# A change to a kernel

A Trainium2 kernel in Tile. Each change is traced through the code before it is run; then its result is given, and at the end why.

## The reference

~~~python
import math
import jax, jax.numpy as jnp
from jax import lax
import numpy as np
D_MODEL = 2048
BATCH = 1
SEQ = 256
DEPTH = 2
N_MIXERS = 2
N_S5 = (DEPTH + 1) // 2
N_CONV = DEPTH // 2
S5_GROUP = 16
S5_GROUPS = D_MODEL // S5_GROUP
S5_STATE = 64
S5_CHUNK = 128
DT_MIN = 1e-3
DT_MAX = 1e-1
CONV_WIDTH = 31
D_FF = ((8 * D_MODEL + 3 * 256 - 1) // (3 * 256)) * 256
ALPHA = (2 * DEPTH) ** 0.25
BETA = (8 * DEPTH) ** -0.25
LN_EPS = 1e-5
N_MOD = 6
kernel_name = 'hybrid_s5_conformer_conv_deepnorm_adaln'
def layer_norm(x, g, b):
    xf = x.astype(jnp.float32)
    mu = jnp.mean(xf, axis=-1, keepdims=True)
    xc = xf - mu
    var = jnp.mean(xc * xc, axis=-1, keepdims=True)
    return (xc * lax.rsqrt(var + LN_EPS) * g.astype(jnp.float32) + b.astype(jnp.float32)).astype(x.dtype)
def _ssm_combine(e1, e2):
    a1, b1 = e1
    a2, b2 = e2
    return a1 * a2, a2 * b1 + b2
def s5_mixer(u, lam_re, lam_im, log_dt, b_re, b_im, c_re, c_im, d_skip, w_glu):
    f32 = jnp.float32
    bsz, seq, d = u.shape
    lam = lax.complex(lam_re.astype(f32), lam_im.astype(f32))
    dt = jnp.exp(log_dt.astype(f32))[:, None]
    a_bar = jnp.exp(lam * dt)
    b_mat = lax.complex(b_re.astype(f32), b_im.astype(f32))
    b_bar = ((a_bar - 1.0) / lam)[..., None] * b_mat
    c_mat = lax.complex(c_re.astype(f32), c_im.astype(f32))
    steps = jnp.arange(1, S5_CHUNK + 1, dtype=f32)[:, None, None]
    a_pow = jnp.exp(lam * dt * steps)
    a_elems = jnp.broadcast_to(a_bar, (bsz, S5_CHUNK, S5_GROUPS, S5_STATE))
    n_chunks = seq // S5_CHUNK
    u_chunks = u.astype(f32).reshape(bsz, n_chunks, S5_CHUNK, S5_GROUPS, S5_GROUP)
    u_chunks = jnp.transpose(u_chunks, (1, 0, 2, 3, 4))
    def chunk_step(h0, u_c):
        bu = jnp.einsum('btgi,gpi->btgp', u_c.astype(jnp.complex64), b_bar)
        _, h_local = lax.associative_scan(_ssm_combine, (a_elems, bu), axis=1)
        h = h_local + a_pow[None] * h0[:, None]
        y_c = jnp.real(jnp.einsum('btgp,gip->btgi', h, c_mat))
        return h[:, -1], y_c
    h_init = jnp.zeros((bsz, S5_GROUPS, S5_STATE), jnp.complex64)
    _, y = lax.scan(chunk_step, h_init, u_chunks)
    y = jnp.transpose(y, (1, 0, 2, 3, 4)).reshape(bsz, seq, d)
    y = jax.nn.gelu(y + d_skip.astype(f32) * u.astype(f32)).astype(u.dtype)
    vg = y @ w_glu
    return vg[..., :d] * jax.nn.sigmoid(vg[..., d:])
def conv_mixer(u, w_pw1, w_dw, b_dw, g_norm, b_norm, w_pw2):
    d = u.shape[-1]
    ab = u @ w_pw1
    v = ab[..., :d] * jax.nn.sigmoid(ab[..., d:])
    v = lax.conv_general_dilated(
        v, w_dw[:, None, :], window_strides=(1,),
        padding=((CONV_WIDTH - 1, 0),),
        dimension_numbers=('NWC', 'WIO', 'NWC'),
        feature_group_count=d) + b_dw
    v = layer_norm(v, g_norm, b_norm)
    return jax.nn.silu(v) @ w_pw2
def swiglu_ffn(u, w_gu, w_down):
    gu = u @ w_gu
    g, v = jnp.split(gu, 2, axis=-1)
    return (jax.nn.silu(g) * v) @ w_down
def setup_inputs(seed: int = 0) -> dict:
    key = jax.random.key(seed)
    ks = jax.random.split(key, 24)
    f32 = jnp.float32
    D, G, P, I, F, W = D_MODEL, S5_GROUPS, S5_STATE, S5_GROUP, D_FF, CONV_WIDTH
    nrm = lambda k, shape, s: jax.random.normal(k, shape, f32) * s
    n_idx = jnp.arange(P, dtype=f32)
    return {
        'x': nrm(ks[0], (BATCH, SEQ, D), 1.0),
        'c': nrm(ks[1], (BATCH, D), 1.0),
        'ada_w': nrm(ks[2], (DEPTH, D, N_MOD * D), 0.1 * D ** -0.5),
        'ada_b': nrm(ks[3], (DEPTH, N_MOD * D), 0.01),
        'ln_g': 1.0 + nrm(ks[4], (DEPTH, 2, D), 0.01),
        'ln_b': nrm(ks[5], (DEPTH, 2, D), 0.01),
        's5_lam_re': -0.5 + nrm(ks[6], (N_S5, G, P), 0.01),
        's5_lam_im': math.pi * n_idx + nrm(ks[7], (N_S5, G, P), 0.01),
        's5_log_dt': jax.random.uniform(ks[8], (N_S5, G), f32, math.log(DT_MIN), math.log(DT_MAX)),
        's5_b_re': nrm(ks[9], (N_S5, G, P, I), (2 * I) ** -0.5),
        's5_b_im': nrm(ks[10], (N_S5, G, P, I), (2 * I) ** -0.5),
        's5_c_re': nrm(ks[11], (N_S5, G, I, P), (2 * P) ** -0.5),
        's5_c_im': nrm(ks[12], (N_S5, G, I, P), (2 * P) ** -0.5),
        's5_d': nrm(ks[13], (N_S5, D), 1.0),
        's5_w_glu': nrm(ks[14], (N_S5, D, 2 * D), BETA * D ** -0.5),
        'cv_w_pw1': nrm(ks[15], (N_CONV, D, 2 * D), D ** -0.5),
        'cv_w_dw': nrm(ks[16], (N_CONV, W, D), W ** -0.5),
        'cv_b_dw': nrm(ks[17], (N_CONV, D), 0.01),
        'cv_norm_g': 1.0 + nrm(ks[18], (N_CONV, D), 0.01),
        'cv_norm_b': nrm(ks[19], (N_CONV, D), 0.01),
        'cv_w_pw2': nrm(ks[20], (N_CONV, D, D), BETA * D ** -0.5),
        'ffn_w_gu': nrm(ks[21], (DEPTH, D, 2 * F), D ** -0.5),
        'ffn_w_down': nrm(ks[22], (DEPTH, F, D), BETA * F ** -0.5),
    }
def reference(x, c, ada_w, ada_b, ln_g, ln_b, s5_lam_re, s5_lam_im, s5_log_dt, s5_b_re, s5_b_im,
              s5_c_re, s5_c_im, s5_d, s5_w_glu, cv_w_pw1, cv_w_dw, cv_b_dw, cv_norm_g, cv_norm_b,
              cv_w_pw2, ffn_w_gu, ffn_w_down):
    c_act = jax.nn.silu(c)
    for i in range(DEPTH):
        mod = c_act @ ada_w[i] + ada_b[i]
        sh_m, sc_m, gt_m, sh_f, sc_f, gt_f = [m[:, None, :] for m in jnp.split(mod, N_MOD, axis=-1)]
        j = i // N_MIXERS
        h = x * (1.0 + sc_m) + sh_m
        if i % N_MIXERS == 0:
            y = s5_mixer(h, s5_lam_re[j], s5_lam_im[j], s5_log_dt[j], s5_b_re[j], s5_b_im[j],
                         s5_c_re[j], s5_c_im[j], s5_d[j], s5_w_glu[j])
        else:
            y = conv_mixer(h, cv_w_pw1[j], cv_w_dw[j], cv_b_dw[j], cv_norm_g[j], cv_norm_b[j], cv_w_pw2[j])
        x = layer_norm(ALPHA * x + (1.0 + gt_m) * y, ln_g[i, 0], ln_b[i, 0])
        h = x * (1.0 + sc_f) + sh_f
        y = swiglu_ffn(h, ffn_w_gu[i], ffn_w_down[i])
        x = layer_norm(ALPHA * x + (1.0 + gt_f) * y, ln_g[i, 1], ln_b[i, 1])
    return x
_drawn_inputs = setup_inputs
def setup_inputs(seed=0):
    import zlib
    import numpy as np
    out = dict(_drawn_inputs(seed))
    spreads = {}
    factors = {'ada_b': 6.92,
     'ln_g': 2.769,
     'ln_b': 2.701,
     's5_lam_re': 64.0,
     's5_lam_im': 64.0,
     's5_log_dt': 64.0,
     's5_b_re': 64.0,
     's5_b_im': 64.0,
     's5_c_re': 64.0,
     's5_c_im': 64.0,
     'cv_b_dw': 8.0,
     'cv_norm_g': 64.0,
     'cv_norm_b': 64.0}
    for name, (base, spread) in spreads.items():
        noise = np.random.default_rng([zlib.crc32(name.encode()), seed]).standard_normal(out[name].shape)
        drawn = base * np.exp(spread * noise) if base else spread * noise
        out[name] = __import__('jax').numpy.asarray(drawn.astype(out[name].dtype))
    for name, factor in factors.items():
        out[name] = (out[name] * factor).astype(out[name].dtype)
    return out
~~~

## The kernel

This version passes the check below. Parts that the changes do not touch are left out, as marked.

~~~python
import math
from contextlib import ExitStack
import numpy as np
import concourse.bass as bass
import concourse.tile as tile
from concourse import mybir
from concourse.masks import make_identity
from concourse._compat import with_exitstack
F32 = mybir.dt.float32
F32R = mybir.dt.float32r
I32 = mybir.dt.int32
AF = mybir.ActivationFunctionType
ALU = mybir.AluOpType
ADD, SUB, MUL = ALU.add, ALU.subtract, ALU.mult
PSUM = bass.MemoryType.PSUM
P = 128
D = 2048
NCH = D // P
SEQ = 256
# ... lines 20 to 30 left out
GELU_C = 2.0 * math.sqrt(2.0 / math.pi)
def _pi_pieces(bits, count):
    rest, pieces = math.pi / 2, []
    for _ in range(count):
        e = math.floor(math.log2(rest))
        q = 2.0 ** (e - bits + 1)
        p = math.floor(rest / q) * q
# ... lines 38 to 41 left out
class Ops:
# ... lines 43 to 82 left out
    def sincos(self, s_out, c_out, x):
        sh = x.shape
        m, kf, r, z, sp, cp = (self.tmp(sh) for _ in range(6))
        self.ts(m, x, 2.0 / math.pi, MUL, MAGIC, ADD)
# ... lines 87 to 124 left out
class S5:
    def __init__(self, tc, const, ident, psum, psum_tag, psum2):
# ... lines 127 to 130 left out
        self.keep = self.keep_ctx.enter_context(tc.tile_pool(name="s5keep", bufs=1))
# ... lines 132 to 137 left out
    def start_work(self):
        w = self.work = self.work_ctx.enter_context(self.tc.tile_pool(name="s5work", bufs=1, side="right", reuse_waits="tile"))
# ... lines 140 to 178 left out
    def turn_mats(self):
        nc, cm = self.nc, self.cm
        for q, n in enumerate(self.nat):
            src = n.rearrange("p (a i) -> p a i", i=GI) if q == 0 else n.rearrange("p (i a) -> p i a", i=GI)
            for h in range(4):
# ... lines 184 to 188 left out
                for r in range(2):
                    nc.scalar.activation(
                        out=cm[:, 2 * q + r, :, 4 * h:4 * h + 4].rearrange("p j i -> p i j"), in_=bv[:, r],
                        func=AF.Copy, scale=-1.0 if q == 1 and r == 1 else 1.0)
                yield
    def prep(self, pp):
# ... lines 195 to 210 left out
        t1, t2, am1, rec = (v.tmp(sh) for _ in range(4))
# ... lines 212 to 215 left out
        v.tt(t1, lr, lr, MUL)
        v.tt(t2, li, li, MUL)
        v.tt(t1, t1, t2, ADD)
        nc.vector.reciprocal(out=rec, in_=t1)
        v.tt(t1, am1, lr, MUL)
        v.tt(t2, ai, li, MUL)
        v.tt(t1, t1, t2, ADD)
        v.tt(cfr, t1, rec, MUL)
        v.tt(t1, ai, lr, MUL)
        v.tt(t2, am1, li, MUL)
        v.tt(t1, t1, t2, SUB)
        v.tt(cfi, t1, rec, MUL)
# ... lines 228 to 304 left out
    def weights(self, ct):
# ... lines 306 to 313 left out
        for par in range(2):
            ps = slice(64 * par, 64 * par + 64)
            nc.scalar.copy(out=mc[ps, 0:4, :, par], in_=qc[ps, :, 4 * k:4 * k + 4])
            nc.scalar.activation(out=mc[ps, 4:6, :, par], in_=qc[ps, 0:3:2, 4 * k:4 * k + 4], func=AF.Copy, scale=-1.0)
# ... lines 318 to 403 left out
):
    nc = tc.nc
    const = ctx.enter_context(tc.tile_pool(name="const", bufs=1))
    rawp = ctx.enter_context(tc.tile_pool(name="raw", bufs=4))
    accp = ctx.enter_context(tc.tile_pool(name="acc", bufs=4, space=PSUM))
    auxp = ctx.enter_context(tc.tile_pool(name="aux", bufs=3, space=PSUM))
    tp = ctx.enter_context(tc.tile_pool(name="tmp", bufs=2))
# ... lines 411 to 420 left out
        at = 0
# ... lines 422 to 438 left out
    s5_pp = s5_prep.enter_context(tc.tile_pool(name="s5prep", bufs=1, side="right"))
# ... lines 440 to 446 left out
    X = const.tile([P, NCH, SEQ], F32, name="X")
    c_act = const.tile([P, NCH], F32, name="c_act")
    nc.scalar.activation(out=c_act, in_=c_col, func=AF.Sigmoid)
    nc.vector.tensor_tensor(out=c_act, in0=c_act, in1=c_col, op=MUL)
    c_rep = const.tile([P, NCH, 32], F32, name="c_rep")
    nc.vector.tensor_copy(out=c_rep, in_=bc(c_act, 2, 32))
    mod = [const.tile([P, 6, NCH], F32, name=f"mod{i}") for i in range(2)]
    def load_unit(src, k0, kn, segs):
        r = rawp.tile([P, 4, 512], F32, tag="raw", name="raw")
        at = 0
# ... lines 457 to 477 left out
    def ada_block(layer, j, q):
        acc = auxp.tile([P, 512], F32, tag="ada", name="ada", bufs=1)
# ... lines 480 to 495 left out
    class AdaQueue:
        def __init__(self, parts):
            self.todo = [(l, j, b, k) for l, j, b in parts for k in range(NCH if b == 0 else NCH // 2)]
            self.credit = 0.0
            self.rate = 0.0
            self.hold = False
        def tick(self):
            self.credit = min(self.credit + self.rate, 1.5)
            while self.credit >= 1.0 and not self.hold:
# ... lines 505 to 510 left out
        def step(self):
# ... lines 512 to 519 left out
            if k == 0:
                self.acc = sp_ada.tile([P, D], F32, tag="adaacc", name="adaacc")
# ... lines 522 to 528 left out
            if kk < NCH - 1:
                return
            h = 32 * nb
            def total():
                ps = auxp.tile([P, 512], F32, tag="ada", name="adar", bufs=1)
# ... lines 534 to 548 left out
    def queue_behind(instructions):
        st = ExitStack()
        for i in instructions:
            st.enter_context(tc.issue_after(i.ins))
# ... lines 553 to 561 left out
    class Stats:
# ... lines 563 to 574 left out
        def add(self, i, z):
            sq = self.sp.tile([P, 2, SEQ], F32, tag="lnsq", name="lnsq", bufs=2)
            act = nc.scalar.activation(out=sq, in_=z, func=AF.Square)
# ... lines 578 to 591 left out
        def finish(self):
# ... lines 593 to 606 left out
            nc.scalar.activation(out=t, in_=b[:, 0:64], func=AF.Square, scale=math.sqrt(0.5) / D)
# ... lines 608 to 629 left out
    def gemm(wsrc, k0, kch, segs, xhi, xlo, wp, feed=None, ahead=None, banks=((0, 1), (2, 3)), before=None):
        acc = [accp.tile([P, 2, SEQ], F32, tag="acc", name="acc") for _ in range(2)]
        units = list(range(0, kch, 4))
        for u, u0 in enumerate(units):
            kn = min(4, kch - u0)
            if not feed:
                later.tick()
                ada.tick()
# ... lines 638 to 685 left out
    def fold(name, g, b, sc1, sh):
        hg, hb = const2.tile([P, NCH], F32, name=name + "g"), const2.tile([P, NCH], F32, name=name + "b")
# ... lines 688 to 691 left out
    def scaled(name, v, f):
        t = const2.tile([P, NCH], F32, name=name)
        nc.vector.tensor_scalar(out=t, in0=v, scalar1=f, scalar2=None, op0=MUL)
        return t
    def affine(out_, in_, g, b):
        return nc.scalar.activation(out=out_, in_=in_, func=AF.Identity, scale=g, bias=b)
    class Entry:
        def __init__(self, sp, stats, hi, lo, hg, hb, xg, xb):
            self.sp, self.stats, self.hg, self.hb, self.xg, self.xb = sp, stats, hg, hb, xg, xb
            self.hi, self.lo = (t[:, 0:NCH * EW].rearrange("p (k n) -> p k n", n=EW) for t in (hi, lo))
# ... lines 702 to 723 left out
        def panel(self, wsrc, segs, ahead, wp):
            sp = self.sp
            acc = [accp.tile([P, 2, SEQ], F32, tag="acc", name="acc").rearrange("p a b -> p (a b)") for _ in range(2)]
            acc += [aux("acc"), auxp.tile([P, 512], F32, tag="ada", name="acc", bufs=1)]
# ... lines 728 to 754 left out
    def entry_gated(a, b, sp):
        s = sp.tile([P, SEQ], F32, tag="h0", name="h0", bufs=1)
        nc.vector.tensor_scalar(out=b[0], in0=b[0], scalar1=b[1], scalar2=None, op0=SUB)
        nc.scalar.activation(out=s, in_=b[0], func=AF.Sigmoid)
# ... lines 759 to 775 left out
    def gated(wsrc, off, width, sp, entry=None, **kw):
# ... lines 777 to 782 left out
        acc = gemm(wsrc, 0, NCH, segs, xhh, xhl, banks=((0, 2), (1, 3)), **kw)
        t = sp.tile([P, 2, SEQ], F32, tag="sg", name="sg", bufs=2)
        for i, ab in enumerate(acc):
            nc.scalar.activation(out=t[:, i], in_=ab[:, 1], func=AF.Sigmoid)
# ... lines 787 to 790 left out
    class Output:
# ... lines 792 to 794 left out
        def start(self):
            raw = sp_ada.tile([P, D], F32, tag="adaacc", name="lngb")[0:6]
# ... lines 797 to 801 left out
            for i in range(0, 6, 2):
                later.put(1 + i // 2, lambda i=i: self.scale(i, "hf"))
                later.put(1 + i // 2, lambda i=i: self.scale(i + 1, "hf"))
# ... lines 805 to 816 left out
        def scale(self, i, tag):
# ... lines 818 to 821 left out
        def bank(self, t, q):
            if (t, q) not in self.banks:
                if (t, q) == (0, 1):
                    b = auxp.tile([P, 512], F32, tag="ada", name="out", bufs=1)
# ... lines 826 to 838 left out
        def finish(self, stats):
            sp, s, (z, sq) = self.sp, stats.s, stats.tail
            self.scale(6, "sg")
            self.scale(7, "sg")
# ... lines 843 to 860 left out
                eng.tensor_copy(out=ms[:, :, 3 * r:3 * r + 3:2], in_=bc(h, 2, 2))
            v.ts(m, b[:, 0:2], 1.0 / D, MUL)
            v.stt(t, m, 0.5, m, MUL, MUL)
            v.stt(hv, b[:, 2:4], 0.5 / D, t, MUL, SUB)
            v.ts(m, m, -1.0, MUL)
            hi_lo_hi(nc.gpsimd, 0, m)
            inverse_std(v, y, hv, t)
            v.stt(t, hv, 2.0, y, MUL, MUL)
            hi_lo_hi(nc.vector, 1, t)
            for t in range(2):
                nc.tensor.transpose(b[0:6, (1 + t) * P:(2 + t) * P], ms[:, t], ident)
            rows = sp.tile([6, SEQ], F32R, tag="lnrows", name="lnrows", bufs=1)
            v.e.tensor_copy(out=rows, in_=b[0:6, P:P + SEQ])
            ov = out[0].rearrange("(c two) d -> two c d", two=2)
            for n in range(8):
                t, q = n % 2, n // 2
                if n == 2:
                    self.turn(6, (1,))
                    self.turn(7, (1,))
                bk, o = self.bank(t, q), self.o[:, n]
                nc.tensor.matmul(bk, rows[:, t * HALF:(t + 1) * HALF], self.gb[:, 512 * q:512 * q + 512], start=False, stop=True)
                if n % 2:
                    v.ts(o, bk, y[:, t:t + 1], MUL)
                else:
                    nc.scalar.mul(o, bk, y[:, t:t + 1])
                nc.sync.dma_start(ov[t][:, 512 * q:512 * q + 512], o)
    def ffn(layer, gt, stats, wp, sp, fp, entry, ahead=None, output=None, follow=None):
        f0, out = 0, None
        for part, nf in enumerate((24, 20)):
            fh = fp.tile([P, 24, SEQ], F32R, tag="fh", name=f"fh{layer}{part}")
            fl = fp.tile([P, 24, SEQ], F32R, tag="fl", name=f"fl{layer}{part}")
            for f in range(0, nf, 2):
                if f0 + f == 0:
                    vs = entry.panel(ffn_w_gu[layer], gu_cols(0), gu_cols(2), wp)
                    for i in range(2):
                        (g, cg, _), (v, cv, t) = vs[i], vs[2 + i]
                        s = sp.tile([P, SEQ], F32, tag="h0", name="h0", bufs=1)
                        nc.vector.tensor_scalar(out=g, in0=g, scalar1=cg, scalar2=None, op0=SUB)
                        nc.scalar.activation(out=s, in_=g, func=AF.Sigmoid)
                        nc.vector.tensor_tensor(out=g, in0=g, in1=s, op=MUL)
                        nc.vector.scalar_tensor_tensor(out=v, in0=v, scalar=cv, in1=g, op0=SUB, op1=MUL)
                    split(t, fh[:, f:f + 2], fl[:, f:f + 2])
                    ada.credit = -3.0
                    continue
                acc = gemm(ffn_w_gu[layer], 0, NCH, gu_cols(f0 + f), xhh, xhl, wp, banks=((0, 2), (1, 3)))
                t = sp.tile([P, 2, SEQ], F32, tag="sg", name="fsg", bufs=2)
                for i, gv in enumerate(acc):
                    nc.scalar.activation(out=t[:, i], in_=gv[:, 0], func=AF.Sigmoid)
                    nc.vector.tensor_tensor(out=t[:, i], in0=gv[:, 0], in1=t[:, i], op=MUL)
                    nc.vector.tensor_tensor(out=t[:, i], in0=gv[:, 1], in1=t[:, i], op=MUL)
                split(t, fh[:, f:f + 2], fl[:, f:f + 2])
            ada.finish(layer, 5)
            for q in range(4):
                ada.hold = part == 1 and q == 3
                if ada.hold and output:
                    output.start()
                if ada.hold and follow:
                    out = follow()
                ys = gemm(ffn_w_down[layer], f0, nf, [(512 * q, 512)], chunks(fh), chunks(fl), wp,
                          ahead=ahead if part == 1 and q == 3 else None)
                ada.hold = False
                for i in range(2):
                    residual(ys[i], gt, 4 * q + 2 * i, stats if part == 1 else None)
                    if part == 1 and q == 3 and follow:
                        out.split(6 + i)
            f0 += nf
        return out
    hh_all, hl_all = (const.tile([P, NCH * EW], F32R, name=n) for n in ("hh", "hl"))
    hh, hl = (t[:, 0:NCH * SEQ].rearrange("p (k t) -> p k t", t=SEQ) for t in (hh_all, hl_all))
    xhh, xhl = chunks(hh), chunks(hl)
    parts = [(j, q) for q in range(4) for j in (0, 1)] + [(2, q) for q in range(4)] + [(3, 0), (3, 1)]
    block = None
    def ada_turn():
        nonlocal block
        if block and block[1] == 4:
            next(block[0], None)
            block = None
    def ada_units(n):
        nonlocal block
        for _ in range(n):
# ... lines 941 to 947 stand in the diff
            block[1] += 1
    for i, _ in enumerate(s5.turn_mats()):
        if i > 3:
            ada_units(1)
    s5.prep(s5_pp)
    for _ in s5.matrices(0, nc.vector):
        pass
    s5.quarter(0)
    s5_prep.close()
    s5.start_work()
    w = s5.work
    def load_x(q):
        for t in range(2):
            nc.sync.dma_start(
                X.rearrange("c k (t p) -> c k t p", t=2)[:, 4 * q:4 * q + 4, t],
                x[0].rearrange("(c two) (k p) -> two c k p", two=2, p=P)[t][:, 4 * q:4 * q + 4])
    load_x(0)
    ada_units(4)
    vec = columns("vec", [rows_of(v) for v in (s5_d, cv_b_dw, cv_norm_g, cv_norm_b)])
    d_col, cb_col, cg_col, cnb_col = (vec[:, 16 * i:16 * i + 16] for i in range(4))
    plan = [4] + [2, 3] * 8
    hmod = s5.keep.tile([P, 2, 2, NCH], F32, name="hmod")
    def half_mod(q):
        while len(parts) > 12 - 2 * q or block and len(parts) == 12 - 2 * q and block[1] < 4:
            ada_units(1)
        ada_turn()
        s4 = slice(4 * q, 4 * q + 4)
        b = aux("hmod")
        for h in range(2):
            nc.tensor.matmul(b[:, 8 * h:8 * h + 8], s5.sel[:, 2 * h:2 * h + 2].rearrange("p a t b -> p (a t b)"), mod[0][:, 0:2, s4], start=h == 0, stop=h == 1)
        nc.scalar.copy(out=hmod[:, :, :, s4], in_=b[:, 0:16].rearrange("p (h j k) -> p h j k", h=2, j=2))
    def inputs(ct):
        b = aux("xt")
        xc = X[:, ct].rearrange("c (t p) -> c t p", t=2)
        for t in range(2):
            nc.tensor.transpose(b[:, t * P:(t + 1) * P], xc[:, t], ident)
        for h in range(2):
            for i in range(4):
                o, a = 64 * h + 32 * (i // 2), 32 * i
                nc.tensor.matmul(b[a:a + 32, (2 + h) * P:(3 + h) * P], xc[:, i % 2, o:o + 32], ident, start=True, stop=True)
        if ct % 4 == 0:
            half_mod(ct // 4)
        u = w.tile([P, SEQ], F32, tag="u", name="u", bufs=3)
        uh = w.tile([P, 2, HALF], F32, tag="uh", name="uh", bufs=2)
        for h in range(2):
            affine(uh[:, h], b[:, (2 + h) * P:(3 + h) * P], hmod[:, h, 1, ct:ct + 1], hmod[:, h, 0, ct:ct + 1])
        affine(u, b[:, :SEQ], mod[0][:, 1, ct:ct + 1], mod[0][:, 0, ct:ct + 1])
# ... lines 995 to 1009 stand in the diff
    extra = s5.matrices(1, nc.gpsimd)
    tabs, held, coming = {}, None, None
    mctx = ExitStack()
    def start_dense():
        nonlocal const2, wp
        const2 = ctx.enter_context(tc.tile_pool(name="const2", bufs=1, reuse_waits="tile"))
        wp = mctx.enter_context(tc.tile_pool(name="w", bufs=2, reuse_waits="tile"))
        for u in range(2):
# ... lines 1018 to 1024 stand in the diff
                    load_x(ct // 4 + 1)
                s5.weights(ct + 1)
                ada_units(plan[ct + 1] > 0)
                tabs[ct + 1] = s5.tables(ct + 1)
            if held:
                y = s5.read_out(*held)
            if ct + 1 < NCH:
                u, uh = inputs(ct + 1)
                ada_units(plan[ct + 1] > 1)
                coming = ct + 1, u, s5.drive(ct + 1, uh)
                ada_units(plan[ct + 1] - 2)
            else:
                if ct + 1 == NCH:
                    s5.keep_ctx.close()
                    start_dense()
            turns = list(gelu(*held[:2], y)) if held else []
            def between():
                if turns:
                    turns.pop(0)()
            if 0 <= ct < NCH:
                held = ct, now[1], *s5.scan(ct, now[2], tabs.pop(ct), between)
                if ct % 4 == 3 and ct < 11:
                    extra = s5.matrices(ct // 4 + 2, nc.gpsimd)
                next(extra, None)
                if ct % 4 == 1 and ct < 12:
                    s5.quarter(ct // 4 + 1)
            while turns:
                between()
    def s5_end():
        y = s5.read_out(*held)
        for fn in gelu(*held[:2], y):
            fn()
        s5.work_ctx.close()
    ada = AdaQueue([(0, 3, 2), (0, 4, 0), (0, 5, 0)] + [(1, j, 0) for j in range(6)])
    def load_vectors():
        nonlocal row_of, fold32
        ab = rows_in("adab1", [rows_of(ada_b[1:2])], nc.gpsimd)
        ln = rows_in("ln", [rows_of(v.rearrange("a b d -> (a b) d")) for v in (ln_g, ln_b)], nc.gpsimd)
        rt = []
        for h in range(2):
            t = sp.tile([P, 2, SEQ], F32, tag="hf", name="rt", bufs=2).rearrange("p a b -> p (a b)")[:64].rearrange("p (k c) -> p k c", c=32)
            n = min(16, WIDTH - 16 * h)
            if n < 16:
                nc.gpsimd.memset(t[:, n:], 0.0)
            nc.gpsimd.dma_start(t[:, :n], cv_w_dw[0, 16 * h:16 * h + n].rearrange("k (a c) -> a k c", c=32))
            rt.append(t)
        row_of = const2.tile([P, 4, P], F32, name="row_of")
        nc.gpsimd.memset(row_of, 0.0)
        for i in range(4):
            nc.gpsimd.memset(row_of[32 * i:32 * i + 1, i, :], 1.0)
        fold32 = const2.tile([P, 32], F32, name="fold32")
        for i in range(1, 4):
            nc.gpsimd.tensor_tensor(out=fold32, in0=ident[:, 0:32] if i == 1 else fold32, in1=ident[:, 32 * i:32 * i + 32], op=ADD)
        later.put(4, lambda: turn_vectors(ab, ln, rt))
    def turn_vectors(ab, ln, rt):
        nonlocal ln_col, wtap
        ab_col.append(turned_rows("adab1", ab, const2))
        t = turned_rows("lncol", ln, const2)
        ln_col = t[:, 0:64], t[:, 64:128]
        wtap = const2.tile([P, 8, 64], F32, name="wtap")
        b = aux("wt")
        for g in range(8):
            nc.tensor.transpose(b[:, 64 * g:64 * g + 64], rt[g // 4][:, 4 * (g % 4):4 * (g % 4) + 4].rearrange("p a b -> p (a b)"), ident[:64, :64])
        nc.vector.tensor_copy(out=wtap, in_=b.rearrange("p (g a) -> p g a", a=64))
    def ln_gb(i, j):
        o = 16 * (2 * i + j)
# ... lines 1091 to 1099 stand in the diff
            layer, j = (i, 3) if k == 0 else (i + 1, 0)
            ada.finish(layer, j)
            ada.finish(layer, j + 1)
            g, b = ln_gb(i, k)
            hg, hb = fold(name, g, b, mod[layer][:, j + 1], mod[layer][:, j])
            e = Entry(sp, stats, *raw, hg, hb, scaled(name + "xg", g, ALPHA), scaled(name + "xb", b, ALPHA))
            for p in range(pairs):
                later.put(1 + p // 2, lambda p=p: e.split(p))
            return e
        f0ctx = ExitStack()
        for i in range(8):
            if i == 7:
                fp = f0ctx.enter_context(tc.tile_pool(name="f0", bufs=1, reuse_waits="tile"))
                raw = [fp.tile([P, 24, SEQ], F32R, tag=n, name="raw").rearrange("p a b -> p (a b)") for n in ("fh", "fl")]
# ... lines 1114 to 1123 stand in the diff
        entry.split(7)
        stats = Stats("ln01", sp)
        ada.rate = 0.6
        entry = ffn(0, mod[0][:, 5], stats, wp, sp, fp, entry, (cv_w_pw1[0], [(0, 256), (D, 256)]),
                    follow=lambda: enter("m1", stats, 0, 1, (hh_all, hl_all), 6))
        f0ctx.close()
        cvctx = ExitStack()
        cp = cvctx.enter_context(tc.tile_pool(name="cv", bufs=1, reuse_waits="tile"))
        V = cp.tile([P, NCH, SEQ], F32, name="V")
        LP = WIDTH - 1 + SEQ + 1
        dramp = mctx.enter_context(tc.tile_pool(name="dram", bufs=1, space=bass.MemoryType.DRAM))
        pad = [cp.tile([P, 2, LP], F32, name=f"pad{i}") for i in range(2)]
        for p in pad:
            nc.vector.memset(p[:, :, :WIDTH - 1], 0.0)
            nc.vector.memset(p[:, :, LP - 1:], 0.0)
        cstats = Stats("cln", sp)
        def conv_in(i, t):
            p = pad[i % 2]
            for k in range(2):
                ch = 2 * i + k
                nc.scalar.copy(out=p[:, k, WIDTH - 1:LP - 1].rearrange("p (c t) -> p t c", t=2), in_=t[:, k].rearrange("p (t c) -> p t c", t=2))
                scr = dramp.tile([P, LP], F32, name=f"scr{ch}")
                nc.scalar.dma_start(scr, p[:, k])
                vs = cp.tile([P, 4, LP - 3], F32, tag="vs", name="vs", bufs=4)
                for a in range(4):
                    nc.scalar.dma_start(vs[32 * a:32 * a + 32], scr[:, a:a + LP - 3].rearrange("(q c) t -> c q t", c=32))
                lw = cp.tile([P, 4, 8, 32], F32, tag="lw", name="lw", bufs=2)
                nc.gpsimd.tensor_tensor(
                    out=lw, in0=fold32.unsqueeze(1).unsqueeze(1).broadcast_to([P, 4, 8, 32]),
                    in1=bc(wtap[:, :, 4 * ch:4 * ch + 4].rearrange("p g q -> p q g"), 3, 32), op=MUL)
                later.put((5 if i == 6 else 2) + k, lambda ch=ch, lw=lw, vs=vs: conv_out(ch, vs, lw))
        def conv_out(ch, vs, lw):
            acc = aux("conv")[:, :SEQ]
            for g in range(8):
                for q in range(4):
                    nc.tensor.matmul(acc[32 * q:32 * q + 32, :], lw[:, q, g, :], vs[:, q, 4 * g:4 * g + SEQ], start=g == 0, stop=g == 7)
            o, a = V[:, ch].rearrange("p (t c) -> p c t", t=2), acc.rearrange("p (c t) -> p c t", t=2)
            if ch < 2:
                affine(o, a, 1.0, cb_col[:, ch:ch + 1])
                if ch == 1:
                    later.put(1, lambda: cstats.begin(V[:, 0:2]))
                    later.put(1, lambda: cstats.add(0, V[:, 0:2]))
                return
            nc.vector.scalar_tensor_tensor(
                out=o, in0=a, scalar=cb_col[:, ch:ch + 1], in1=cstats.shift.rearrange("p (t c) -> p c t", t=2), op0=ADD, op1=SUB)
            if ch % 2 == 1:
                cstats.add(ch // 2, V[:, ch - 1:ch + 1])
        for i in range(8):
            t = gated(cv_w_pw1[0], 256 * i, D, sp, entry if i == 0 else None, wp=wp,
                      ahead=(cv_w_pw2[0], [(0, 512)]) if i == 7 else None)
            conv_in(i, t)
        later.flush()
        def swish(i, r):
            s2 = slice(2 * i, 2 * i + 2)
            if i == 0:
                h = sp.tile([P, 2, SEQ], F32, tag="hf", name="hf", bufs=2)
                for ch in range(2):
                    gcol, bcol = cg_col[:, ch:ch + 1], cnb_col[:, ch:ch + 1]
                    normal(V[:, ch:ch + 1], r)
                    m1 = nc.scalar.activation(out=h[:, ch], in_=V[:, ch], func=AF.Sigmoid, scale=gcol, bias=bcol)
                    nc.vector.tensor_scalar(out=V[:, ch], in0=V[:, ch], scalar1=gcol, scalar2=bcol, op0=MUL, op1=ADD)
                    nc.vector.tensor_tensor(out=h[:, ch], in0=h[:, ch], in1=V[:, ch], op=MUL)
                    m2 = nc.vector.tensor_copy(out=hh[:, ch], in_=h[:, ch])
                    nc.gpsimd.tensor_tensor(out=hl[:, ch], in0=h[:, ch], in1=hh[:, ch].bitcast(F32), op=SUB)
                return m1, m2
            normal(V[:, s2], r)
            h = sp.tile([P, 2, SEQ], F32, tag="hf", name="hf", bufs=2)
            for k in range(2):
                ch = 2 * i + k
                gcol, bcol = cg_col[:, ch:ch + 1], cnb_col[:, ch:ch + 1]
                nc.scalar.activation(out=h[:, k], in_=V[:, ch], func=AF.Sigmoid, scale=gcol, bias=bcol)
                m1 = affine(V[:, ch], V[:, ch], gcol, bcol)
            nc.gpsimd.tensor_tensor(out=h, in0=h, in1=V[:, s2], op=MUL)
            return [m1] + split3(h, hh[:, s2], hl[:, s2])
        feed = Feed(cstats, swish)
        ada.finish(1, 2)
        stats = Stats("ln10", sp)
        f1ctx = ExitStack()
        for q in range(4):
            if q == 3:
                ada.hold = True
                raw = [fp.tile([P, 24, SEQ], F32R, tag=n, name="raw").rearrange("p a b -> p (a b)") for n in ("fh", "fl")]
                entry = enter("f1", stats, 1, 0, raw, 6)
            ys = gemm(cv_w_pw2[0], 0, NCH, [(512 * q, 512)], xhh, xhl, wp, feed if q == 0 else None,
# ... lines 1208 to 1212 left out
            if q == 0:
                cvctx.close()
                fp = f1ctx.enter_context(tc.tile_pool(name="f1", bufs=1, reuse_waits="tile"))
        ada.hold = False
        stats = Stats("ln11", sp, True)
        output = Output(sp, ln_gb(1, 1)[0])
# ... lines 1219 to 1238 left out
~~~

## The check

Each version is built for the chip and then run in the instruction-level simulator with its race detector on. The run must end, and the outputs must be finite and agree with the reference within bounds. A version can fail by a data race, a semaphore race, a deadlock, NaN or inf, wrong values, a read of memory that it has not written, or a refusal by the build. The simulator fills memory that was never written with NaN and refuses most reads of bytes that still belong to an earlier tile. Tile gives a tile its slot at its first write; tiles of one tag take their slots in the order in which the code first writes them, while other ready work may be reordered; a deadlock over slots is found when the kernel is built.

## Change 1, to the kernel above

~~~diff
--- before.py
+++ after.py
@@ -941,7 +941,6 @@
             ada_turn()
             if not block:
                 if not parts:
-                    ada.hold = False
                     return
                 block = [ada_block(0, *parts.pop(0)), 0]
             next(block[0])
@@ -995,15 +994,15 @@
         nc.scalar.mul(X[:, ct], b[:, :SEQ], ALPHA)
         return u, uh
     def gelu(ct, u, y):
-        vv, t1, t2 = (w.tile([P, SEQ], F32, tag=f"gl{i}", name=f"gl{i}", bufs=1) for i in range(3))
+        vv = w.tile([P, SEQ], F32, tag="gl", name="gl", bufs=1)
         def first():
             nc.vector.scalar_tensor_tensor(out=vv, in0=u, scalar=d_col[:, ct:ct + 1], in1=y[:, :SEQ], op0=MUL, op1=ADD)
-            nc.scalar.activation(out=t1, in_=vv, func=AF.Square, scale=math.sqrt(0.044715))
+            nc.scalar.activation(out=u, in_=vv, func=AF.Square, scale=math.sqrt(0.044715))
         def second():
-            nc.vector.scalar_tensor_tensor(out=t1, in0=t1, scalar=1.0, in1=vv, op0=ADD, op1=MUL)
-            nc.scalar.activation(out=t2, in_=t1, func=AF.Sigmoid, scale=GELU_C)
+            nc.vector.scalar_tensor_tensor(out=u, in0=u, scalar=1.0, in1=vv, op0=ADD, op1=MUL)
+            nc.scalar.activation(out=u, in_=u, func=AF.Sigmoid, scale=GELU_C)
         def third():
-            nc.vector.tensor_tensor(out=vv, in0=vv, in1=t2, op=MUL)
+            nc.vector.tensor_tensor(out=vv, in0=vv, in1=u, op=MUL)
             nc.scalar.copy(out=hh[:, ct], in_=vv)
             nc.gpsimd.tensor_tensor(out=hl[:, ct], in0=vv, in1=hh[:, ct].bitcast(F32), op=SUB)
         return first, second, third
@@ -1018,7 +1017,7 @@
             ready.append(Unit(wp, s5_w_glu[0], 4 * u, 4, [(0, 256), (D, 256)]))
     const2 = wp = ln_col = wtap = fold32 = row_of = None
     with tc.manual_schedule(engines={mybir.EngineType.PE}):
-        for ct in range(-1, NCH + 1):
+        for ct in range(-1, NCH):
             now, y = coming, None
             if ct + 1 < NCH:
                 if (ct + 1) % 4 == 1 and ct < 12:
@@ -1091,9 +1090,9 @@
         return ln_col[0][:, o:o + 16], ln_col[1][:, o:o + 16]
     with mctx:
         sp = mctx.enter_context(tc.tile_pool(name="s", bufs=1, reuse_waits="tile"))
+        sp_ada = mctx.enter_context(tc.tile_pool(name="ada", bufs=1, reuse_waits="tile"))
         stats = Stats("ln00", sp)
-        ada.rate = 0.6
-        ada.hold = True
+        ada.rate = 0.9
         for k in range(12):
             later.put(1 + k, lambda: ada_units(1))
         def enter(name, stats, i, k, raw, pairs):
@@ -1114,10 +1113,8 @@
                 entry = enter("f0", stats, 0, 0, raw, 7)
             t = gated(s5_w_glu[0], 256 * i, D, sp, wp=wp, ahead=(ffn_w_gu[0], gu_cols(0)) if i == 7 else None,
                       before=s5_end if i == 0 else None)
-            if i > 3:
-                ada.hold = i == 6
+            ada.hold = i == 6
             if i == 0:
-                sp_ada = mctx.enter_context(tc.tile_pool(name="ada", bufs=1, reuse_waits="tile"))
                 later.put(10, load_vectors)
             residual(t, mod[0][:, 2], 2 * i, stats)
         ada.hold = False
~~~

### Trace

1. Diff in order.
 - `ada_units` loses `ada.hold = False` at the point where `parts` is empty.
 - `gelu` drops SBUF tags gl0, gl1 and gl2 for one tag "gl" [128,256] F32, and writes its intermediates into `u` (tag "u", bufs=3).
 - The S5 loop ends at ct=15 instead of 16.
 - Pool `ada` opens before the i loop. It used to open after i=0, once `s5_end` had closed `s5work`.
 - `ada.rate` goes from 0.6 to 0.9, and the initial hold goes away.
 - `ada.hold = i == 6` now runs for every i.

2. Does overwriting `u` change the gelu values? `first` reads `u` and `y` into vv, then Square writes 0.044715·v² over `u`. `second` forms (1+u)·vv in `u`, then a Sigmoid in place. `third` forms vv·u. That is the old formula with `u` standing for t1 and then t2. All operands are F32 SBUF tiles of shape [128,256]. The in-place forms map element i to element i with both ends identical, so no partial overlap arises. The Vector/Scalar alternation consists of plain tile dependences, which the framework turns into waits.

3. Does anything read `u` after `first`? `inputs` returns `u, uh`. `drive` receives `uh`, `scan` receives `now[2]` and the tables, and X takes its scaled copy from PSUM `b`. `held[:2]` carries `u` to gelu only. A second gelu on the same `held` would now compute from a sigmoid, so the number of calls matters.

4. Loop by hand.
 - ct=-1: held is None, inputs(0).
 - ct=0: inputs(1), scan(0), held=0.
 - ct=1: read_out(0), inputs(2), gelu(0), scan(1).
 - ct=15 formerly: read_out(14), `ct + 1 == NCH` closes keep and starts dense, gelu(14), scan(15), held=15.
 - ct=16 formerly: read_out(15) and gelu(15), after which `s5_end` did chunk 15 again with an unspoiled `u`.

 Now ct=16 is gone, and `s5_end` does chunk 15 exactly once. The in-place change and the shorter range fit together, and `keep_ctx.close()` with `start_dense()` still runs at ct=15.

5. Is hh[:,15] written before it is read? Its only writer is now `s5_end`, passed as `before=s5_end if i == 0 else None`. The call point inside `gemm` is left out. The 16 chunks go in units of four, so chunk 15 is needed only by the fourth unit, and a hook with this name has that purpose. The old code would have hidden a late call. This stays a residual risk.

6. Slots of tag "u": at trip ct, tiles ct-1, ct and ct+1 are live, which is three. The write of ct+2 comes in the next trip, after gelu(ct-1) has been emitted, and needs nothing later than itself. Three buffers suffice. Tag "gl" has one buffer as gl0 had. The GpSimd read in `third` is an accessor of the old tile, so the next `first` waits for it.

7. Can `ada_units` now collide with the queue? Both `ada_block` and the queue's `total` take PSUM tag "ada", bufs=1. The block list is 8+4+2=14 blocks of 4 units, 56 in all. Taking `turn_mats` as two sources by four, it yields 8 times, and i>3 gives 4 units. Then come 4 more, then plan entries 0..15: 4 + 8·2 + 7·3 = 41. Together that is 49, leaving at most 7 (`half_mod` can only pull more forward). `later.put(1 + k, ...)` for 12 entries, one per tick, spends them by about tick 7, and the eighth call runs `ada_turn`, which closes the last block.

8. When does the queue first want that bank? Its first part (0,3,2) has 8 steps. With rate 0.9 and cap 1.5, tick 1 gives 0.9 and no step, tick 2 is capped at 1.5 and steps, ticks 3 to 6 step at about 1.4, 1.3, 1.2, 1.1, tick 7 misses just under 1.0, ticks 8, 9 and 10 step. The eighth step is at about tick 10, so `total` comes no earlier. The last ordinary block is closed at tick 8. `later.tick()` precedes `ada.tick()` in the gemm. The visible steps before `total` use the SBUF tile "adaacc"; the product lines are left out. No open block meets a `total` on these counts.

9. Does removing `ada.hold = False` leave the queue stuck? Hold starts False in `__init__` and nothing sets it True before i=6. After i=6 it is True through the i=7 gemm, as before, and `ada.hold = False` follows the loop. It also no longer releases the hold early.

10. Does `sp_ada` exist at the first step? Steps can start at tick 2, inside i=0. The pool is opened above `Stats("ln00", sp)`, ahead of every gemm. Leaving it after i=0 would have been a fault; the move closes that.

11. Layer-1 vectors: `later.put(10, load_vectors)` is issued after i=0 (tick 4), runs near tick 14, and `turn_vectors` near tick 18. Layer-1 queue parts come after 8+16+16=40 steps, beyond tick 40 at rate 0.9 unless a finish forces them. `enter` at i=7 forces only layer 0. ab_col's second entry is in place by then.

12. Space: "adaacc" is 2048·4 = 8192 bytes per partition and now coexists with `s5work`, which gave back two tiles of 1024 bytes. Net growth in the i=0 window is 6144 bytes. Later, with `s5work` closed, the same left-side pools plus `ada` also carry fh and fl at 24·256·4 = 24576 bytes each, 49152 together, and that passes. So the window fits if `s5work` is no larger than 49152 bytes plus whatever is free there. Most of its tiles are left out, so the total cannot be formed. This is the second residual risk.

13. Raw ring: queue loads may join raw (bufs=4) while `s5_end` is pending. Their consumers need no result of `s5_end`, and the scheduler may order other ready work, so no circular wait shows.

14. Weighing: values, slots, the PSUM bank order and pool visibility all close. What stays open is the room for 8 KiB beside `s5work` and the hidden call point of `before`. The riskiest new access is the in-place Square over `u`. It is closed by `range(-1, NCH)`, which leaves one gelu per chunk. The forecast is a pass; a space refusal by the build is the likeliest alternative.

Verdict before the run: it passes the check (chance of passing: 77 in 100).

### Result

The version passed the check.

## Why change 1 passed

A near version gave wrong values:

~~~text
output 0 (1, 256, 2048): relative error 4.583e-02 (under 2e-2 is asked for); farthest at (0, 101, 1202): 3.805129051208496 for 4.457284927368164
~~~

From that version to this one:

~~~diff
--- before.py
+++ after.py
@@ -1018,5 +1018,5 @@
     const2 = wp = ln_col = wtap = fold32 = row_of = None
     with tc.manual_schedule(engines={mybir.EngineType.PE}):
-        for ct in range(-1, NCH + 1):
+        for ct in range(-1, NCH):
             now, y = coming, None
             if ct + 1 < NCH:
~~~

The risk is that `gelu` now destroys its input. `nc.scalar.activation(out=u, in_=vv, func=AF.Square, ...)` and the later Sigmoid leave sigmoid values in `u`, so each `u` can go through `gelu` only once. `for ct in range(-1, NCH)` ensures this: trip ct runs `gelu` for chunk ct-1, so the loop ends with chunk 14, and `s5_end` handles chunk 15 once.

The near version keeps the in-place `gelu` but has `range(-1, NCH + 1)`. Its extra trip, ct=16, still finds `held` at chunk 15 and runs `turns = list(gelu(*held[:2], y))`. `s5_end` then calls `gelu` on the same `held`. Its `first` multiplies `d_col` by the sigmoid values instead of the input, and `third` writes wrong finite values over `hh[:, 15]` and `hl[:, 15]`.

The message gives relative error 4.583e-02, finite. Its farthest point, column 1202, lies outside columns 1920 to 2047 of chunk 15; the GLU matmul and the later layers mix the channels, so this fits. The old kernel also ran chunk 15 twice, but its separate `t1` and `t2` left `u` intact.

The deciding rule comes from the code: a tile overwritten in place has no second valid use as the original. Ordering the accesses does not restore its value.

On a chip. No chip run of this version is shown, and a pass in the simulator leaves that open.

The trace in hindsight. The forecast was right. Steps 3 and 4 decided it: a second `gelu` on one `held` would read a sigmoid, and the shorter range leaves one call per chunk.

Step 3 is false in "`held[:2]` carries `u` to gelu only" as an account of who receives `u`: `s5.read_out(*held)` receives it too. Its body is left out. In this version each `read_out` is called before that chunk's `gelu`, so the conclusion stands.

Step 2 says too much in "All operands are F32 SBUF tiles of shape [128,256]": `d_col[:, ct:ct + 1]` is a single column, `hh` is `F32R`, and the memory of `y` is not printed, since `read_out` is left out. The in-place forms on `u` and `vv` do have that dtype and shape, so the conclusion stands.

Step 5 rested on the hidden call point of `before`, step 7 on the hidden length of `self.nat`, step 8 on the hidden credit subtraction, step 12 on hidden `s5work` tiles, and step 13 on a guess about the scheduler. The pass settles that chunk 15 arrives in time, that the build finds room for `adaacc`, and that no deadlock arises there.

To carry over. When a helper is changed to use its input tile as scratch, count every call that receives that tile, including a last loop trip and a closing function that handle the same chunk.
